# A change to a kernel

A Trainium2 kernel in raw Bass. Each change is traced through the code before it is run; then its result is given, and at the end why.

## The inputs

From the reference program:

~~~python
D_MODEL = 1024
BATCH = 1
SEQ = 256
DEPTH = 2
CHUNK = 64
HEAD_DIM = 64
N_MIXERS = 4
GROUP_WIDTH = D_MODEL // N_MIXERS
D_MIX = N_MIXERS * GROUP_WIDTH
SWA_HEADS = GROUP_WIDTH // HEAD_DIM
SWA_KV_HEADS = SWA_HEADS // 2
SWA_WINDOW = 128
SWA_WIN_CHUNKS = -(-SWA_WINDOW // CHUNK)
DSA_HEADS = GROUP_WIDTH // HEAD_DIM
DSA_Q_RANK = D_MODEL // 8
IDX_HEADS = 4
IDX_DIM = 32
DSA_TOPK = 256
DSA_QBLOCK = 128
MLSTM_HEADS = GROUP_WIDTH // HEAD_DIM
MLSTM_CONV = 4
S5_GROUP_CH = 16
S5_GROUPS = GROUP_WIDTH // S5_GROUP_CH
S5_STATE = 64
D_FF = 2816
N_SUB = 3
ALPHA = (2 * DEPTH) ** 0.25
BETA = (8 * DEPTH) ** -0.25
LN_EPS = 1e-5
NEG_INF = -1e30
N_SOFTMAX_HEADS = SWA_HEADS + DSA_HEADS
D_IN = sum(IN_SIZES)
kernel_name = "hybrid_chunk_causal_parallel_heads"
~~~

The reference program's inputs, by name, type and shape:

~~~text
x: float32 [1, 256, 1024]
c: float32 [1, 1024]
ada_w: float32 [2, 1024, 9216]
ada_b: float32 [2, 9216]
ln_g: float32 [2, 3, 1024]
ln_b: float32 [2, 3, 1024]
ffn_w13: float32 [2, 2, 1024, 5632]
ffn_w2: float32 [2, 2, 2816, 1024]
w_in: float32 [2, 1024, 2092]
w_out: float32 [2, 1024, 1024]
sinks: float32 [2, 4]
w_uq: float32 [2, 128, 256]
w_iq: float32 [2, 128, 128]
conv_w: float32 [2, 4, 512]
conv_b: float32 [2, 512]
ig_b: float32 [2, 4]
fg_b: float32 [2, 4]
mh_norm_g: float32 [2, 256]
lam_re: float32 [2, 16, 64]
lam_im: float32 [2, 16, 64]
log_step: float32 [2, 16]
b_re: float32 [2, 16, 64, 16]
b_im: float32 [2, 16, 64, 16]
c_re: float32 [2, 16, 16, 64]
c_im: float32 [2, 16, 16, 64]
d_skip: float32 [2, 256]
glu_w: float32 [2, 256, 256]
glu_b: float32 [2, 256]
~~~

## The kernel

This version passes the check below. Parts that the changes do not touch are left out, as marked.

~~~python
from contextlib import ExitStack
# ... lines 2 to 7 stand in the diff
AX = mybir.AxisListType.X
P = 128
D = 1024
KT = D // P
T = 256
DEPTH = 2
D_FF = 2816
CW = 256
CHUNKS = D_FF // CW
PAIRS = CHUNKS // 2
MIX_CHUNKS = 6
GPL = 2 * CHUNKS + MIX_CHUNKS
G_MIX = CHUNKS
G_FFN2 = CHUNKS + MIX_CHUNKS
HD = 64
H = 4
N_SUB = 3
# ... lines 25 to 48 left out
LOADS = [2] * CHUNKS + [len(p) for p in MIX_PIECES] + [2] * CHUNKS
LOADS_PER_LAYER = [sum(LOADS[s::2]) for s in range(2)]
LOADS_BEFORE = [sum(LOADS[g % 2:g:2]) for g in range(GPL)]
R_LNG, R_LNB, R_CW, R_CB, R_MHG, R_DS, R_GB, R_LR, R_LI, ROWS = 0, 24, 48, 64, 68, 70, 72, 74, 82, 90
# ... lines 53 to 59 stand in the diff
          d_skip, glu_w, glu_b, out):
# ... lines 61 to 68 stand in the diff
            return sems[name]
        w_in_ring = [sb(f"w_in_ring{s}", [P, KT, 512]) for s in range(2)]
        w_out_ring = [sb(f"w_out_ring{s}", [P, 2, D]) for s in range(2)]
        arena = sb("arena", [P, 6144])
        ada_ring = [arena[:, s * 2304:(s + 1) * 2304].rearrange("p (t n) -> p t n", n=CW) for s in range(2)]
        h_ring = arena[:, 4608:5632].rearrange("p (s n) -> p s n", n=T)
# ... lines 75 to 80 left out
        uT = sb("uT", [P, KT, T])
# ... lines 82 to 101 left out
        mod_a = sb("mod_a", [P, N_SUB, 8])
        mod_b = sb("mod_b", [P, N_SUB, 8])
# ... lines 104 to 118 left out
        iq_sb = sb("iq_sb", [P, P])
# ... lines 120 to 138 stand in the diff
        hs, hn = (work_flat[:, 1536 + 512 * k:2048 + 512 * k].rearrange("p (t h e) -> p t h e", t=2, h=H) for k in range(2))
# ... lines 140 to 146 stand in the diff
             "den", "rden", "k1", "k2", "k_re", "k3", "k4", "k_im", "r0"])}
# ... lines 148 to 154 left out
        def settle(eng):
# ... lines 156 to 161 stand in the diff
            return l * (ADA_PER_LAYER // 2) + (ADA_FIRST // 2 + n // 2) + it_uses
        @block.sync
        def _(sp):
            sp.dma_start(c_sb[:, :], c.rearrange("o (p t) -> p (o t)", t=8)).then_inc(sem("c_loaded"), 16)
            sp.wait_ge(sem("pad_zeroed"), 2)
            def load_ada(l, slot, layer, column, use, wait):
                if wait:
                    settle(sp)
                    sp.wait_ge(sem("acc_step"), use * 16 + (8 * slot - 8))
                sp.dma_start(ada_ring[slot][:, 0:8, :],
                             ada_w[layer, :, column].rearrange("o (p t) n -> p (o t) n", t=8)
                             ).then_inc(sem(f"ada_loaded{slot}"), 16)
                sp.dma_start(ada_ring[slot][0:1, 8, :], ada_b[layer, column]
                             ).then_inc(sem(f"ada_loaded{slot}"), 16)
            for n in range(ADA_FIRST):
                load_ada(0, n % 2, slice(0, 1), slice(n * CW, (n + 1) * CW), n // 2, n >= 2)
# ... lines 178 to 184 stand in the diff
                    cols = bass.ds(column + off, CW)
# ... lines 186 to 191 stand in the diff
                             ffn_w2[bass.ds(l, 1), f, bass.ds(column, CW), :].rearrange("o (t p) n -> p (o t) n", p=P)
                             ).then_inc(sem(f"w_out_loaded{slot}"), 16)
            def load_ln(l, s):
                for k, src in enumerate((ln_g, ln_b)):
                    sp.dma_start(ln_bc[:, k, :], src[bass.ds(l, 1), s, :].to_broadcast([P, D])
                                 ).then_inc(sem("ln_bc_loaded"), 16)
            with sp.Fori(0, DEPTH) as l:
                L = bass.ds(l, 1)
# ... lines 200 to 213 left out
                for k, src in enumerate((b_re, b_im)):
                    sp.dma_start(b_raw[:, k, :, :], src[L].rearrange("o (i two) p c -> (two p) (o i) c", two=2)).then_inc(pl, 16)
                for k, src in enumerate((c_re, c_im)):
                    for rep in range(2):
                        sp.dma_start(c_blk[:, k, :, rep * 64:(rep + 1) * 64],
                                     src[L].rearrange("o (t g) c p -> (g c) (o t) p", t=2)).then_inc(pl, 16)
                sp.dma_start(glu_sb[:, :, :], glu_w[L].rearrange("o (t p) n -> p (o t) n", p=P)).then_inc(pl, 16)
                sp.dma_start(uq_sb[:, :], w_uq[bass.ds(l, 1)].rearrange("o p n -> p (o n)")).then_inc(pl, 16)
                sp.dma_start(iq_sb[:, :], w_iq[bass.ds(l, 1)].rearrange("o p n -> p (o n)")).then_inc(pl, 16)
                for k in range(2):
# ... lines 224 to 242 stand in the diff
                    sp.wait_ge(sem(f"w_in_used{slot}"), ring_use(l, g) + 1)
                    waited(sp)
                    for dst, src, w in MIX_PIECES[m]:
                        sp.dma_start(w_in_ring[slot][:, :, dst:dst + w],
                                     w_in[L, :, src:src + w].rearrange("o (t p) n -> p (o t) n", p=P)
                                     ).then_inc(sem(f"w_in_loaded{slot}"), 16)
                def load_mix_out(m):
                    g = G_MIX + m
                    slot = g % 2
                    sp.wait_ge(sem(f"w_out_used{slot}"), ring_use(l, g) + 1)
                    waited(sp)
                    t0, tn = OUT_TILES[m][0], len(OUT_TILES[m])
                    sp.dma_start(w_out_ring[slot][:, 0:tn, :],
                                 w_out[L, t0 * P:(t0 + tn) * P, :].rearrange("o (t p) n -> p (o t) n", p=P)
                                 ).then_inc(sem(f"w_out_loaded{slot}"), 16)
                for m in range(2):
                    load_mix_in(m)
                for m in range(2):
# ... lines 261 to 288 stand in the diff
                sp.dma_start(out[0, tt * P:(tt + 1) * P, :], x_sb[:, tt, :]).then_inc(sem("out_stored"), 16)
            sp.wait_ge(sem("out_stored"), 32)
        @block.tensor
        def _(pe):
            for s in range(2):
# ... lines 294 to 299 stand in the diff
                for a in range(2):
# ... lines 301 to 312 left out
            def spread_gate(n):
                for hf in range(2):
                    pe.wait_ge(sem("diag_ready"), n * 2 + (hf + 1))
                    if hf == 1:
                        pe.wait_ge(sem("gate_ready"), n * 2 + hf)
                    pe.matmul(PS[:, 7, :], ones[:, :], diag, start=True, stop=True).then_inc(sem("gate_spread"), 1)
# ... lines 319 to 345 stand in the diff
            def release_out(slot):
                pe.drain().then_inc(sem(f"w_out_used{slot}"), 1)
            def ada_sum(before, n, groups):
                pe.wait_ge(sem("acc_step"), before * 8 + 8)
                if n == 0 and groups is not None:
                    pe.wait_ge(sem("mod_ready"), groups)
                ada_cols(n % 2, n)
# ... lines 353 to 356 left out
            pe.wait_ge(sem("block_mask_ready"), 1)
            pe.wait_ge(sem("mod_ready"), 3)
            turn(x_sb, 0, None)
            with pe.Fori(0, DEPTH) as l:
                pe.wait_ge(sem("params_loaded"), (l + 1) * (16 * PARAM_DMAS))
                pe.wait_ge(sem("uT_act"), l * 12 + 4)
                pe.wait_ge(sem("uT_dve"), l * 12 + 4)
# ... lines 364 to 376 stand in the diff
                for k in range(2):
# ... lines 378 to 383 left out
                for k in range(2):
# ... lines 385 to 395 stand in the diff
                pe.wait_ge(sem("uT_act"), l * 12 + 8)
                pe.wait_ge(sem("uT_dve"), l * 12 + 8)
# ... lines 398 to 440 left out
                def half(h):
# ... lines 442 to 539 left out
                def y_chunk(m):
                    g = G_MIX + m
                    pe.wait_ge(sem(f"w_out_loaded{g % 2}"), ring_use(l, g) * 16 + 16)
                    for k, kt in enumerate(OUT_TILES[m]):
                        for b in range(4):
                            tt, hf = b // 2, b % 2
# ... lines 546 to 580 left out
                mm.then_inc(sem("hn_turned"), 1)
# ... lines 582 to 586 left out
                pe.wait_ge(sem("uT_act"), l * 12 + 12)
# ... lines 588 to 606 stand in the diff
        @block.vector
        def _(v):
            v.sem_inc(sem("h_done"), 2)
# ... lines 610 to 612 left out
            for h in range(H):
                v.scalar_tensor_tensor(bias_a[:, h, :], dist[:, :], -SLOPES_A[h], mask_a, ALU.mult, ALU.add
                                       ).then_inc(sem("bias_a_ready"), 1)
            v.wait_ge(sem("mask_turned"), 1)
            v.tensor_copy(block_mask[:, :], PS[:, 4, 0:P]).then_inc(sem("block_mask_ready"), 1)
# ... lines 618 to 621 left out
            def ada_chunk(slot, loaded, n, first=False):
                v.wait_ge(sem(f"ada_loaded{slot}"), loaded)
                if not first:
                    v.wait_ge(sem("ada_summed"), n - 1)
                w = ada_ring[slot]
                for t in range(8):
                    if t:
                        v.wait_ge(sem("acc_step"), n * 8 + t)
                    ins = v.scalar_tensor_tensor(acc[slot][:, :], w[:, t, :], cs[:, t:t + 1],
                                                 w[:, 8, :] if t == 0 else acc[slot][:, :], ALU.mult, ALU.add)
                    ins.then_inc(sem("acc_step"), 1)
            def mod_cols(dst, width, summed):
                v.wait_ge(sem("ada_summed"), summed)
                v.tensor_copy(mod[:, dst], PS[:, 6, 0:width]).then_inc(sem("mod_ready"), 1)
            def mod_ab(s, lng, n, mods):
                v.wait_ge(sem("mod_ready"), mods)
                sh, scl = mod[:, 24 * s:24 * s + 8], mod[:, 24 * s + 8:24 * s + 16]
                if lng is None:
                    v.tensor_scalar(mod_a[:, s, :], scl, 1.0, None, ALU.add).then_inc(sem("mod_step"), 1)
                    v.tensor_copy(mod_b[:, s, :], sh).then_inc(sem("mod_step"), 1)
                    v.tensor_copy(t8, sh).then_inc(sem("mod_step"), 1)
                else:
                    g, b = prm[:, R_LNG + 8 * lng:R_LNG + 8 * lng + 8], prm[:, R_LNB + 8 * lng:R_LNB + 8 * lng + 8]
                    v.scalar_tensor_tensor(mod_a[:, s, :], scl, 1.0, g, ALU.add, ALU.mult).then_inc(sem("mod_step"), 1)
                    v.wait_ge(sem("mod_step"), n * 3)
# ... lines 647 to 660 stand in the diff
                    k = 24 * s + 16 + 4 * hf
                    v.tensor_tensor(diag.rearrange("p (a b) -> p a b", a=4), ident[:, :].unsqueeze(1).to_broadcast([P, 4, P]),
                                    mod[:, k:k + 4].unsqueeze(2).to_broadcast([P, 4, P]), ALU.mult
                                    ).then_inc(sem("diag_ready"), 1)
# ... lines 665 to 671 stand in the diff
                v.wait_ge(sem("x_ready"), n * 2 + 2)
                for tt in range(2):
                    for hf in range(2):
                        b = 2 * tt + hf
# ... lines 676 to 699 left out
            v.sem_inc(sem("y_read"), 4)
            v.wait_ge(sem("cs_ready"), 1)
            for gr in range(3):
                for n in range(4):
                    k = 4 * gr + n
# ... lines 705 to 712 stand in the diff
# ... lines 713 to 746 left out
                s5(v.tensor_tensor(S5["k3"], S5["k3"], S5["k4"], ALU.subtract))
# ... lines 748 to 755 stand in the diff
                s5(v.tensor_tensor(bt[3], b_raw[:, 0, :, :], kim, ALU.mult))
                for two_ in range(2):
                    ph = slice(64 * two_, 64 * two_ + 64)
                    v.tensor_tensor(b_blk[ph, 0, :, 16 * two_:16 * two_ + 16], bt[0][ph], bt[1][ph], ALU.subtract
# ... lines 760 to 766 left out
# ... lines 767 to 792 stand in the diff
# ... lines 793 to 795 left out
                    tl = slice(2 * b, 2 * b + 2)
# ... lines 797 to 809 left out
                def s5_rotate_out(b):
# ... lines 811 to 814 left out
                    tl = slice(2 * b, 2 * b + 2)
                    v.tensor_tensor(tiles2(tmp[0]), st_re[:, tl, :], cos_t[:, tl, :], ALU.mult)
# ... lines 817 to 823 stand in the diff
                s5_rotate_in(2)
# ... lines 825 to 831 stand in the diff
# ... lines 832 to 836 left out
                v.tensor_tensor(rows[:, 2, :], rows[:, 0, :], bsum, ALU.subtract).then_inc(sem("r_row_ready"), 1)
# ... lines 838 to 842 left out
                v.scalar_tensor_tensor(rows[:, 3, :], bsum, -1.0, gmx, ALU.mult, ALU.subtract).then_inc(sem("rows_ready"), 1)
# ... lines 844 to 909 left out
                v.wait_ge(sem("bias_a_ready"), 4)
# ... lines 911 to 970 left out
                v.tensor_tensor(hs8, hs8, over_e(mu), ALU.subtract).then_inc(sem("hn_step"), 1)
# ... lines 972 to 979 left out
                v.wait_ge(sem("hn_turned"), l + 1)
                v.wait_ge(sem("sig_ready"), l + 1)
# ... lines 982 to 1025 stand in the diff
                a.activation(S5["rho"], S5["lrdt"], ACT.Exp)
                a.wait_ge(sem("angle_ready"), l + 1)
                a.activation(S5["sin"], S5["r0"], ACT.Sin)
# ... lines 1029 to 1039 stand in the diff
                    a.wait_ge(sem("z_ready"), l * NZ + (n + 1))
                    return PS[:, 4 + n % 4, 0:T]
                def z_copy(n, dst, w=T):
                    a.activation(dst, z_in(n)[:, 0:w], ACT.Copy).then_inc(sem("z_read"), 1)
                z_copy(0, udT[:, 0, :])
# ... lines 1045 to 1050 left out
                a.wait_ge(sem("ln_bc_used"), l * 3 + 2)
# ... lines 1052 to 1111 left out
                for t in range(2):
                    ins = a.activation(tmp[2][:, t * T:(t + 1) * T], PS[:, 7, t * T:(t + 1) * T], ACT.Tanh, scale=0.25,
                                       bias=gb_half[:, t:t + 1])
                ins.then_inc(sem("glu_tanh"), 1)
                a.wait_ge(sem("oa_ready"), l + 1)
                a.activation(oT[:, 0:2, :].rearrange("p a b -> p (a b)"), PS[:, 4, :], ACT.Copy).then_inc(sem("oa_read"), 1)
# ... lines 1118 to 1120 left out
                a.activation(work[0][:, :, :], work[0][:, :, :], ACT.Exp).then_inc(sem("w_exp"), 1)
# ... lines 1122 to 1136 stand in the diff
                g.memset(ada_ring[s][:, 8, :], 0.0).then_inc(sem("pad_zeroed"), 1)
# ... lines 1138 to 1143 left out
            g.memset(work[0][:, 0, 0:P], 0.0).then_inc(sem("const_step"), 1)
# ... lines 1145 to 1164 left out
            g.sem_inc(sem("ln_bc_used"), 1)
            g.wait_ge(sem("x_loaded"), 32)
            g.sem_inc(sem("x_ready"), 2)
            def residual(l, s):
# ... lines 1169 to 1179 left out
                g.wait_ge(sem("x_ready"), n * 2 + 4)
# ... lines 1181 to 1206 stand in the diff
# ... lines 1207 to 1209 left out
                    g.tensor_tensor(st_im[:, tl, :], st_im[:, tl, :], t_im, ALU.subtract).then_inc(sem("rotated_in"), 1)
                for b in range(4):
                    tl = slice(2 * b, 2 * b + 2)
                    g.wait_ge(sem("rotating_out"), l * 4 + (b + 1))
                    t4 = [tmp[q].rearrange("p (a b) -> p a b", a=2) for q in range(4)]
                    g.tensor_tensor(st_re[:, tl, :], t4[0], t4[1], ALU.subtract).then_inc(sem("rotated_out"), 1)
                    g.tensor_tensor(st_im[:, tl, :], t4[2], t4[3], ALU.add).then_inc(sem("rotated_out"), 1)
# ... lines 1217 to 1254 left out
~~~

## The check

Each version is built for the chip and then run in the instruction-level simulator with its race detector on. The run must end, and the outputs must be finite and agree with the reference within bounds. A version can fail by a data race, a semaphore race, a deadlock, NaN or inf, wrong values, a read of memory that it has not written, or a refusal by the build. The simulator fills memory that was never written with NaN and refuses most reads of bytes that still belong to an earlier tile.

## Change 1, to the kernel above

~~~diff
--- before.py
+++ after.py
@@ -2,6 +2,7 @@
 import concourse.bass as bass
 from concourse import mybir
 F32 = mybir.dt.float32
+F32R = mybir.dt.float32r
 BF16 = mybir.dt.bfloat16
 ALU = mybir.AluOpType
 ACT = mybir.ActivationFunctionType
@@ -53,7 +54,10 @@
 PARAM_DMAS = 24
 ADA_FIRST = 12
 ADA_PER_LAYER = 36
+ADA_FFN1 = 20
+MODS = 9
 TURN_ORDER = [0, 1, 4, 5, 2, 3, 6, 7]
+ROT_STEPS = 54
 NZ = 24
 def trunk(nc, x, c, ada_w, ada_b, ln_g, ln_b, ffn_w13, ffn_w2, w_in, w_out, sinks, w_uq, w_iq,
           conv_w, conv_b, ig_b, fg_b, mh_norm_g, lam_re, lam_im, log_step, b_re, b_im, c_re, c_im,
@@ -61,8 +65,11 @@
     ctx = ExitStack()
     with ctx:
         def sb(name, shape, dt=F32):
+            offset[name] = (nc.sbuf_base + 31) // 32 * 32
             return ctx.enter_context(nc.sbuf_tensor(name, shape, dt))
-        sems = {}
+        def over(name, of, shape, skip=0):
+            return nc.alloc_sbuf_tensor_at(name, shape, F32R, offset=offset[of] + 4 * skip)
+        sems, offset = {}, {}
         def sem(name):
             if name not in sems:
                 sems[name] = ctx.enter_context(nc.semaphore(name))
@@ -120,19 +127,21 @@
         sinks_sb = sb("sinks_sb", [P, 2, H])
         gate_bias = sb("gate_bias", [H, 2])
         s5p = sb("s5p", [P, 24, 8])
-        udT = sb("udT", [P, 2, T])
-        kiT = sb("kiT", [P, T])
-        cqT = sb("cqT", [P, T])
-        kbT = sb("kbT", [P, T])
-        qiT = sb("qiT", [P, T])
-        qbT = sb("qbT", [P, 2, T])
-        qaT = sb("qaT", [P, 2, T])
-        kaT = sb("kaT", [P, 2, T])
+        uT_lo = sb("uT_lo", [P, KT, T])
+        udT, qbT = uT_lo[:, 0:2, :], uT_lo[:, 2:4, :]
+        kiT, cqT, kbT, qiT = (uT_lo[:, 4 + k, :] for k in range(4))
+        rot_flat = sb("rot_flat", [P, 8 * T])
+        qaT, kaT, qkT = (rot_flat[:, a * T:b * T].rearrange("p (t n) -> p t n", n=T) for a, b in ((0, 2), (2, 4), (4, 8)))
         tokv = sb("tokv", [P, 2, 196])
         vaug = sb("vaug", [P, 2, H, 65])
-        qkT = sb("qkT", [P, 4, T])
         sig_o = sb("sig_o", [P, 2, T])
         work_flat = sb("work_flat", [P, 4 * H * 384])
+        w_in_hi = [over(f"w_in_hi{ft}", "work_flat", [P, KT, 2, P], 2048 * ft) for ft in range(2)]
+        w_out_hi = [over(f"w_out_hi{ft}", "work_flat", [P, D], 4096 + D * ft) for ft in range(2)]
+        w_in_lo = [over(f"w_in_lo{s}", f"w_in_ring{s}", [P, KT, 512]) for s in range(2)]
+        w_out_lo = [over(f"w_out_lo{s}", f"w_out_ring{s}", [P, 2, D]) for s in range(2)]
+        h_parts = over("h_parts", "arena", [P, 4, T], 4608)
+        u_hi, u_lo = over("u_hi", "uT", [P, KT, T]), over("u_lo", "uT_lo", [P, KT, T])
         work = [work_flat[:, k * 1536:(k + 1) * 1536].rearrange("p (h n) -> p h n", h=H) for k in range(4)]
         mask_a = work_flat[:, 1536:1920]
         qk_tanh = work_flat[:, 1536:2560]
@@ -140,7 +149,7 @@
         sc = sb("sc", [P, 384])
         m8 = sb("m8", [P, 2, 8])
         small = sb("small", [P, 32, 8])
-        diag = work_flat[:, 5376:5888]
+        diag = sig_o[:, :, :].rearrange("p t n -> p (t n)")
         PS = ctx.enter_context(nc.psum_tensor("PS", [P, 8, 512], F32))
         S5 = {n: s5p[:, k, :] for k, n in enumerate(
             ["dt", "th", "lrdt", "rho", "n", "r", "sin", "sinh", "sh2", "cos", "a_re", "a_im", "am1", "t1", "t2",
@@ -156,6 +165,13 @@
             eng.wait_ge(sem("const_step"), 1)
         def waited(eng):
             eng.sem_inc(sem("waits_passed"), 1)
+        def w_in_tile(ring, slot, ft):
+            return ring[slot][:, :, :].rearrange("p k (h f c) -> p k h f c", h=2, f=2)[:, :, :, ft, :]
+        def ff_tile(l, f, it, j):
+            return l * 44 + it * 4 + (22 * f + 2 * j)
+        def in_loads(l, f, it, j):
+            g = (0, G_FFN2)[f] + j % 2
+            return 16 * (l * LOADS_PER_LAYER[g % 2] + it * 2 + (LOADS_BEFORE[g] + 2 + 2 * (j // 2)))
         def ring_use(l, g, it=0):
             return l * (GPL // 2) + (g // 2 + it)
         def ada_use(l, n, it_uses=0):
@@ -178,7 +194,7 @@
                 if n == 1:
                     for tt in range(2):
                         sp.dma_start(x_sb[:, tt, :], x[0, tt * P:(tt + 1) * P, :]).then_inc(sem("x_loaded"), 16)
-            def load_ffn(l, f, g, slot, column, use):
+            def load_ffn_in(l, f, slot, column, use):
                 sp.wait_ge(sem(f"w_in_used{slot}"), use + 1)
                 waited(sp)
                 for half, off in ((0, 0), (1, D_FF)):
@@ -186,6 +202,7 @@
                     sp.dma_start(w_in_ring[slot][:, :, half * CW:(half + 1) * CW],
                                  ffn_w13[bass.ds(l, 1), f, :, cols].rearrange("o (t p) n -> p (o t) n", p=P)
                                  ).then_inc(sem(f"w_in_loaded{slot}"), 16)
+            def load_ffn_out(l, f, slot, column, use):
                 sp.wait_ge(sem(f"w_out_used{slot}"), use + 1)
                 waited(sp)
                 sp.dma_start(w_out_ring[slot][:, :, :],
@@ -224,19 +241,18 @@
                     sp.dma_start(sinks_sb[:, k, :], sinks[L].to_broadcast([P, H])).then_inc(pl, 16)
                 for k, src in enumerate((ig_b, fg_b)):
                     sp.dma_start(gate_bias[:, k:k + 1], src[L].rearrange("o h -> h o")).then_inc(pl, 16)
-                settle(sp)
-                sp.wait_ge(sem("ln_bc_used"), l * 3 + 1)
-                load_ln(l, 0)
+                load_ffn_in(l, 0, 0, 0, ring_use(l, 0))
+                load_ffn_out(l, 0, 0, 0, ring_use(l, 0))
                 with sp.Fori(0, PAIRS) as it:
                     for j in range(2):
-                        load_ffn(l, 0, j, j, it * 2 * CW + j * CW, ring_use(l, 0, it))
                         for a in range(2):
                             load_ada(l, a, L, bass.ds(3 * D + it * D + (2 * j + a) * CW, CW),
                                      ada_use(l, 0, it * 2 + j), True)
-                load_ffn(l, 0, 10, 0, 10 * CW, ring_use(l, 10))
-                for n in range(4):
-                    load_ada(l, n % 2, L, slice(3 * D + 5 * D + n * CW, 3 * D + 5 * D + (n + 1) * CW),
-                             ada_use(l, 20 + n), True)
+                        load_ffn_in(l, 0, 1 - j, it * 2 * CW + (j + 1) * CW, ring_use(l, j + 1, it))
+                        load_ffn_out(l, 0, 1 - j, it * 2 * CW + (j + 1) * CW, ring_use(l, j + 1, it))
+                sp.wait_ge(sem("ln_bc_used"), l * 3 + 1)
+                waited(sp)
+                load_ln(l, 0)
                 def load_mix_in(m):
                     g = G_MIX + m
                     slot = g % 2
@@ -261,28 +277,35 @@
                     load_mix_out(m)
                 for m in range(2, MIX_CHUNKS):
                     load_mix_in(m)
+                slot2 = G_FFN2 % 2
+                load_ffn_in(l, 1, slot2, 0, ring_use(l, G_FFN2))
                 for m in range(2, MIX_CHUNKS):
                     load_mix_out(m)
                 sp.wait_ge(sem("cols_turned"), l + 1)
+                waited(sp)
                 sp.wait_ge(sem("g_spread"), l + 1)
                 waited(sp)
                 sp.wait_ge(sem("conv_step"), l * 16 + 16)
                 waited(sp)
                 load_ln(l, 1)
+                load_ffn_out(l, 1, slot2, 0, ring_use(l, G_FFN2))
                 sp.wait_ge(sem("pad_zeroed"), l * 2 + 4)
                 waited(sp)
-                with sp.Fori(0, PAIRS) as it:
+                def load_pair(it, ada):
                     for j in range(2):
-                        slot = (G_FFN2 + j) % 2
-                        load_ffn(l, 1, G_FFN2 + j, slot, it * 2 * CW + j * CW, ring_use(l, G_FFN2 + j, it))
-                        load_ada(l, j, slice(DEPTH - 1, DEPTH), bass.ds(it * 2 * CW + j * CW, CW),
-                                 ada_use(l, 24, it), True)
-                load_ffn(l, 1, G_FFN2 + 10, 1, 10 * CW, ring_use(l, G_FFN2 + 10))
-                for n in range(2):
-                    load_ada(l, n, slice(DEPTH - 1, DEPTH), slice(10 * CW + n * CW, 11 * CW + n * CW),
-                             ada_use(l, 34 + n), True)
-                settle(sp)
+                        if ada is not None:
+                            layer, column, use = ada
+                            for a in range(2):
+                                load_ada(l, a, layer, bass.ds(column + (2 * j + a) * CW, CW), use(j), True)
+                        g = G_FFN2 + j + 1
+                        load_ffn_in(l, 1, g % 2, it * 2 * CW + (j + 1) * CW, ring_use(l, g, it))
+                        load_ffn_out(l, 1, g % 2, it * 2 * CW + (j + 1) * CW, ring_use(l, g, it))
+                load_pair(0, (L, 8 * D, lambda j: ada_use(l, ADA_FFN1 + 2 * j)))
+                with sp.Fori(0, 3) as it:
+                    load_pair(it + 1, (slice(DEPTH - 1, DEPTH), it * D, lambda j: ada_use(l, ADA_FFN1 + 4 + 2 * j, it * 2)))
+                load_pair(4, None)
                 sp.wait_ge(sem("ln_bc_used"), l * 3 + 3)
+                waited(sp)
                 load_ln(l, 2)
             for tt in range(2):
                 sp.wait_ge(sem("x_ready"), 2 * N_SUB * DEPTH + 1 + tt)
@@ -294,6 +317,7 @@
                 pe.sem_inc(sem(f"w_in_used{s}"), 1)
                 pe.sem_inc(sem(f"w_out_used{s}"), 1)
             pe.sem_inc(sem("mixer_params_used"), 1)
+            pe.sem_inc(sem("ag_ready"), 2)
             pe.wait_ge(sem("const_step"), 10)
             pe.transpose(PS[:, 4, 0:P], work[0][:, 0, 0:P], ident[:, :]).then_inc(sem("mask_turned"), 1)
             def ada_cols(chunk, base):
@@ -319,27 +343,33 @@
             def seed_y():
                 for b in range(4):
                     pe.matmul(PS[:, b, :], zeros_bf[0:1, 0:P], zeros_bf[0:1, :], start=True, stop=False)
-            def ffn_chunk(l, f, slot, loads, use, tile, last):
-                pe.wait_ge(sem(f"w_in_loaded{slot}"), loads)
+            def ffn_chunk(slot, tile, last):
                 for ft in range(2):
+                    pe.wait_ge(sem("w_in_split"), tile + (ft + 1))
                     pe.wait_ge(sem("h_done"), tile + (ft + 1))
+                    lo = w_in_tile(w_in_lo, slot, ft)
                     for half in range(2):
                         for kt in range(KT):
-                            mm = pe.matmul(PS[:, 4 + ft, half * T:(half + 1) * T],
-                                           w_in_ring[slot][:, kt, half * CW + ft * P:half * CW + (ft + 1) * P],
-                                           uT[:, kt, :], start=(kt == 0), stop=(kt == KT - 1))
+                            hi = w_in_hi[ft][:, kt, half, :]
+                            y = PS[:, 4 + ft, half * T:(half + 1) * T]
+                            pe.matmul(y, hi, u_hi[:, kt, :], start=(kt == 0), stop=False)
+                            pe.matmul(y, hi, u_lo[:, kt, :], start=False, stop=False)
+                            mm = pe.matmul(y, lo[:, kt, half, :], u_hi[:, kt, :], start=False, stop=(kt == KT - 1))
                     mm.then_inc(sem("ag_ready"), 1)
-                pe.wait_ge(sem(f"w_out_loaded{slot}"), use * 16 + 16)
                 for ft in range(2):
+                    pe.wait_ge(sem("w_out_split"), tile + (ft + 1))
                     pe.wait_ge(sem("h_done"), tile + (ft + 3))
                     for tt in range(2):
                         for hf in range(2):
-                            mm = pe.matmul(PS[:, 2 * tt + hf, :], h_ring[:, ft, tt * P:(tt + 1) * P],
-                                            w_out_ring[slot][:, ft, hf * 512:(hf + 1) * 512],
-                                            start=False, stop=(last and ft == 1))
+                            tok, cols = slice(tt * P, (tt + 1) * P), slice(hf * 512, (hf + 1) * 512)
+                            h_hi, h_lo = h_parts[:, 2 + ft, tok], h_parts[:, ft, tok]
+                            y = PS[:, 2 * tt + hf, :]
+                            mm = pe.matmul(y, h_hi, w_out_hi[ft][:, cols], start=False, stop=False)
                             if (ft, tt, hf) == (0, 0, 0):
                                 mm.then_inc(sem(f"w_in_used{slot}"), 1)
-                            elif last and ft == 1:
+                            pe.matmul(y, h_hi, w_out_lo[slot][:, ft, cols], start=False, stop=False)
+                            mm = pe.matmul(y, h_lo, w_out_hi[ft][:, cols], start=False, stop=(last and ft == 1))
+                            if last and ft == 1:
                                 mm.then_inc(sem("y_ready"), 1)
                             elif (ft, tt, hf) == (1, 1, 1):
                                 mm.then_inc(sem(f"w_out_used{slot}"), 1)
@@ -364,13 +394,13 @@
                 pe.transpose(PS[:, 4, 0:ROWS], prow[:, :], ident[0:ROWS, 0:ROWS]).then_inc(sem("prm_turned"), 1)
                 pe.wait_ge(sem("prm_ready"), l + 1)
                 pe.wait_ge(sem("y_read"), l * 12 + 4)
+                pe.wait_ge(sem("uT_split"), l * 8 + 4)
                 seed_y()
                 with pe.Fori(0, PAIRS) as it:
                     for j in range(2):
-                        ffn_chunk(l, 0, j, 16 * (l * LOADS_PER_LAYER[j] + 2 + it * 2), ring_use(l, 0, it),
-                                  l * 44 + it * 4 + 2 * j, False)
+                        ffn_chunk(j, ff_tile(l, 0, it, j), False)
                         for n in (2 * j, 2 * j + 1):
-                            ada_sum(l * 36 + it * 4 + (12 + n), n, l * 12 + it + 3)
+                            ada_sum(l * 36 + it * 4 + (12 + n), n, l * MODS + it + 3)
                 spread_gate(l * 3)
                 pe.wait_ge(sem("b_blk_ready"), l * 4 + 4)
                 pe.wait_ge(sem("gate_ready"), l * 6 + 2)
@@ -385,11 +415,9 @@
                     for t in range(2):
                         mm = pe.transpose(PS[:, 7, (2 * k + t) * P:(2 * k + t + 1) * P], c_blk[:, k, t, :], ident[:, :])
                 mm.then_inc(sem("c_turned"), 1)
-                ffn_chunk(l, 0, 0, 16 * (l * LOADS_PER_LAYER[0] + 12), ring_use(l, 10), l * 44 + 20, True)
+                ffn_chunk(0, ff_tile(l, 0, PAIRS, 0), True)
                 release_out(0)
-                for n in range(4):
-                    ada_sum(l * 36 + (32 + n), n, l * 12 + 8)
-                pe.wait_ge(sem("mod_ready"), l * 12 + 9)
+                pe.wait_ge(sem("mod_ready"), l * MODS + 8)
                 pe.wait_ge(sem("h_done"), l * 44 + 24)
                 pe.wait_ge(sem("cT_ready"), l + 1)
                 turn(xn, l, 0)
@@ -588,19 +616,21 @@
                 pe.wait_ge(sem("uT_dve"), l * 12 + 12)
                 pe.wait_ge(sem("y_read"), l * 12 + 12)
                 seed_y()
-                with pe.Fori(0, PAIRS) as it:
+                pe.wait_ge(sem("uT_split"), l * 8 + 8)
+                def ffn_pair(it, group):
                     for j in range(2):
-                        g = G_FFN2 + j
-                        ffn_chunk(l, 1, g % 2, 16 * (l * LOADS_PER_LAYER[g % 2] + (LOADS_BEFORE[g] + 2) + it * 2),
-                                  ring_use(l, g, it), l * 44 + (22 + 2 * j) + it * 4, False)
-                        ada_sum(l * 36 + it * 2 + (36 + j), j, l * 12 + it + 9)
+                        ffn_chunk((G_FFN2 + j) % 2, ff_tile(l, 1, it, j), False)
+                        if group is not None:
+                            for n in (2 * j, 2 * j + 1):
+                                ada_sum(l * 36 + group * 4 + (12 + ADA_FFN1 + n), n, l * MODS + group + 8)
+                ffn_pair(0, 0)
+                with pe.Fori(0, 3) as it:
+                    ffn_pair(it + 1, it + 1)
+                ffn_pair(4, None)
                 spread_gate(l * 3 + 2)
-                g = G_FFN2 + 10
-                ffn_chunk(l, 1, 1, 16 * (l * LOADS_PER_LAYER[1] + (LOADS_BEFORE[g] + 2)), ring_use(l, g), l * 44 + 42, True)
+                ffn_chunk(1, ff_tile(l, 1, PAIRS, 0), True)
                 release_out(1)
-                for n in range(2):
-                    ada_sum(l * 36 + (46 + n), n, l * 12 + 14)
-                pe.wait_ge(sem("mod_ready"), l * 12 + 15)
+                pe.wait_ge(sem("mod_ready"), l * MODS + 12)
                 pe.wait_ge(sem("h_done"), l * 44 + 46)
                 pe.wait_ge(sem("gate_ready"), l * 6 + 6)
                 turn(xn, l, 2)
@@ -647,14 +677,30 @@
                     v.scalar_tensor_tensor(t8, scl, 1.0, b, ALU.add, ALU.mult).then_inc(sem("mod_step"), 1)
                     v.wait_ge(sem("mod_step"), n * 3 + 2)
                     v.tensor_tensor(mod_b[:, s, :], t8, sh, ALU.add).then_inc(sem("mod_step"), 1)
-            def evac_uT(s, turned, ab):
+            def evac_uT(s, turned, ab, split=None):
+                dst = uT if split is None else uT_lo
                 v.wait_ge(sem("mod_step"), ab * 3)
                 for j in range(4, KT):
                     if j % 2 == 0:
                         v.wait_ge(sem("x_turned"), turned + (TURN_ORDER.index(j + 1) + 1))
-                    v.tensor_scalar(uT[:, j, :], PS[:, 4 + j // 2, (j % 2) * T:(j % 2 + 1) * T], mod_a[:, s, j:j + 1], mod_b[:, s, j:j + 1],
+                    v.tensor_scalar(dst[:, j, :], PS[:, 4 + j // 2, (j % 2) * T:(j % 2 + 1) * T], mod_a[:, s, j:j + 1], mod_b[:, s, j:j + 1],
                                     ALU.mult, ALU.add).then_inc(sem("uT_dve"), 1)
-            def gate_diag(s, n):
+                if split is None:
+                    return
+                v.wait_ge(sem("uT_dve"), turned // 2 + 4)
+                for k in (2, 3):
+                    two = slice(2 * k, 2 * k + 2)
+                    v.tensor_copy(u_hi[:, two, :], uT_lo[:, two, :]).then_inc(sem("uT_high_dve"), 1)
+                for k in (0, 2, 1, 3):
+                    two = slice(2 * k, 2 * k + 2)
+                    if k < 2:
+                        v.wait_ge(sem("uT_high_act"), split * 2 + (k + 1))
+                    else:
+                        v.wait_ge(sem("uT_high_dve"), split * 2 + (k - 1))
+                    v.tensor_tensor(u_lo[:, two, :], uT_lo[:, two, :], u_hi[:, two, :].bitcast(F32), ALU.subtract
+                                    ).then_inc(sem("uT_split"), 1)
+            def gate_diag(s, n, mods):
+                v.wait_ge(sem("mod_ready"), mods)
                 for hf in range(2):
                     if hf:
                         v.wait_ge(sem("gate_spread"), n * 2 + 1)
@@ -665,7 +711,30 @@
             def ffn_tile(ft, tile):
                 v.wait_ge(sem("silu_ready"), tile + (ft + 1))
                 v.tensor_tensor(h_ring[:, ft, :], silu_ring[:, ft, :], PS[:, 4 + ft, T:2 * T], ALU.mult
+                                ).then_inc(sem("h_step"), 1)
+                v.wait_ge(sem("h_step"), tile * 2 + (2 * ft + 1))
+                v.tensor_copy(h_parts[:, 2 + ft, :], h_ring[:, ft, :]).then_inc(sem("h_step"), 1)
+                v.wait_ge(sem("h_step"), tile * 2 + (2 * ft + 2))
+                v.tensor_tensor(h_parts[:, ft, :], h_ring[:, ft, :], h_parts[:, 2 + ft, :].bitcast(F32), ALU.subtract
                                 ).then_inc(sem("h_done"), 1)
+            def w_in_low(slot, ft, tile):
+                v.wait_ge(sem("w_in_high"), tile + 1)
+                v.tensor_tensor(w_in_tile(w_in_lo, slot, ft), w_in_tile(w_in_ring, slot, ft), w_in_hi[ft][:, :, :, :].bitcast(F32),
+                                ALU.subtract).then_inc(sem("w_in_split"), 1)
+            def w_out_low(slot, ft, tile):
+                v.wait_ge(sem("w_out_high"), tile + 1)
+                v.tensor_tensor(w_out_lo[slot][:, ft, :], w_out_ring[slot][:, ft, :], w_out_hi[ft][:, :].bitcast(F32), ALU.subtract
+                                ).then_inc(sem("w_out_split"), 1)
+            def ffn_chunk(slot, tile, ada, more):
+                for ft in range(2):
+                    w_out_low(slot, ft, tile + ft)
+                for ft in range(2):
+                    if ada is not None:
+                        n, use = ada
+                        ada_chunk(ft, 32 * (use + 1), n + ft)
+                    ffn_tile(ft, tile)
+                    if more:
+                        w_in_low(1 - slot, ft, tile + (2 + ft))
             def deepnorm(l, s):
                 n = l * 3 + s
                 v.wait_ge(sem("gate_ready"), n * 2 + 2)
@@ -705,8 +774,10 @@
                     ada_chunk(n % 2, 32 * (k // 2 + 1), k, first=k < 2)
                 mod_cols(slice(8 * gr, 8 * gr + 8), 8, 4 * gr + 4)
             mod_ab(0, None, 0, 3)
-            evac_uT(0, 0, 1)
+            evac_uT(0, 0, 1, 0)
             with v.Fori(0, DEPTH) as l:
+                for ft in range(2):
+                    w_in_low(0, ft, ff_tile(l, 0, 0, 0) + ft)
                 v.wait_ge(sem("prm_turned"), l + 1)
                 v.tensor_copy(prm[:, :], PS[:, 4, 0:ROWS]).then_inc(sem("prm_ready"), 1)
                 v.wait_ge(sem("prm_ready"), l + 1)
@@ -748,8 +819,7 @@
                 s5(v.tensor_tensor(S5["k_im"], S5["k3"], S5["rden"], ALU.mult))
                 kre = S5["k_re"].unsqueeze(2).to_broadcast([P, 8, 16])
                 kim = S5["k_im"].unsqueeze(2).to_broadcast([P, 8, 16])
-                bt = [work[3][:, 0, k * P:(k + 1) * P].rearrange("p (i c) -> p i c", c=16) for k in range(3)] + \
-                     [work[3][:, 1, 0:P].rearrange("p (i c) -> p i c", c=16)]
+                bt = [diag[:, k * P:(k + 1) * P].rearrange("p (i c) -> p i c", c=16) for k in range(4)]
                 s5(v.tensor_tensor(bt[0], b_raw[:, 0, :, :], kre, ALU.mult))
                 s5(v.tensor_tensor(bt[1], b_raw[:, 1, :, :], kim, ALU.mult))
                 s5(v.tensor_tensor(bt[2], b_raw[:, 1, :, :], kre, ALU.mult))
@@ -767,26 +837,20 @@
                 assert step[0] == STEPS
                 with v.Fori(0, PAIRS) as it:
                     for j in range(2):
-                        for ft in range(2):
-                            ffn_tile(ft, l * 44 + it * 4 + 2 * j)
-                            n = 2 * j + ft
-                            ada_chunk(ft, 32 * (ada_use(l, 0, it * 2 + j) + 1), l * 36 + it * 4 + (12 + n))
+                        ffn_chunk(j, ff_tile(l, 0, it, j),
+                                  (l * 36 + it * 4 + (12 + 2 * j), ada_use(l, 0, it * 2 + j)), True)
                     mod_cols(bass.ds(24 + it * 8, 8), 8, l * 36 + it * 4 + 16)
-                gate_diag(0, l * 3)
+                gate_diag(0, l * 3, l * MODS + 3)
                 v.wait_ge(sem("bb_turned"), l + 1)
                 v.tensor_copy(bbT[:, :, :, :].rearrange("p a b c -> p (a b c)"), PS[:, 7, :]).then_inc(sem("bbT_ready"), 1)
                 v.wait_ge(sem("c_turned"), l + 1)
                 v.tensor_copy(cT[:, :, :, :].rearrange("p a b c -> p (a b c)"), PS[:, 7, :]).then_inc(sem("cT_ready"), 1)
-                for ft in range(2):
-                    ffn_tile(ft, l * 44 + 20)
-                    for n in (2 * ft, 2 * ft + 1):
-                        ada_chunk(n % 2, 32 * (ada_use(l, 20 + n) + 1), l * 36 + (32 + n))
-                mod_cols(slice(64, 72), 8, l * 36 + 36)
-                mod_ab(1, 0, l * 3 + 1, l * 12 + 9)
-                mod_ab(2, 1, l * 3 + 2, l * 12 + 9)
+                ffn_chunk(0, ff_tile(l, 0, PAIRS, 0), None, False)
+                mod_ab(1, 0, l * 3 + 1, l * MODS + 8)
+                mod_ab(2, 1, l * 3 + 2, l * MODS + 8)
                 deepnorm(l, 0)
                 evac_uT(1, l * 24 + 8, l * 3 + 2)
-                gate_diag(1, l * 3 + 1)
+                gate_diag(1, l * 3 + 1, l * MODS + 6)
                 def tiles2(ap):
                     return ap.rearrange("p (a b) -> p a b", a=2)
                 def s5_rotate_in(b):
@@ -817,7 +881,7 @@
                     v.tensor_tensor(tiles2(tmp[1]), st_im[:, tl, :], sin_t[:, tl, :], ALU.mult)
                     v.tensor_tensor(tiles2(tmp[2]), st_re[:, tl, :], sin_t[:, tl, :], ALU.mult)
                     v.tensor_tensor(tiles2(tmp[3]), st_im[:, tl, :], cos_t[:, tl, :], ALU.mult).then_inc(sem("rotating_out"), 1)
-                v.wait_ge(sem("rot_step"), l * 48 + 48)
+                v.wait_ge(sem("rot_step"), (l + 1) * ROT_STEPS)
                 s5_rotate_in(0)
                 s5_rotate_in(1)
                 s5_scan(0)
@@ -825,7 +889,6 @@
                 s5_scan(1)
                 s5_rotate_in(3)
                 s5_scan(2)
-                v.wait_ge(sem("gate_spread"), l * 6 + 4)
                 v.wait_ge(sem("ln_f_ready"), l + 1)
                 lf, bsum, gmx = (work[3][0:H, k, 0:T] for k in (1, 2, 3))
                 v.scalar_tensor_tensor(lf, rows[:, 1, :], 0.0, lf, ALU.min, ALU.subtract).then_inc(sem("lf_ready"), 1)
@@ -982,44 +1045,76 @@
                 for t in range(2):
                     v.scalar_tensor_tensor(oT[:, 4 + t, :], PS[:, 6, t * T:(t + 1) * T], col(R_MHG, t), sig_o[:, t, :],
                                            ALU.mult, ALU.mult).then_inc(sem("oc_ready"), 1)
+                for ft in range(2):
+                    w_in_low(G_FFN2 % 2, ft, ff_tile(l, 1, 0, 0) + ft)
                 deepnorm(l, 1)
-                evac_uT(2, l * 24 + 16, l * 3 + 3)
-                with v.Fori(0, PAIRS) as it:
+                evac_uT(2, l * 24 + 16, l * 3 + 3, l * 2 + 1)
+                def ffn_pair(it, group):
                     for j in range(2):
-                        ffn_tile(0, l * 44 + it * 4 + (22 + 2 * j))
-                        ada_chunk(j, 32 * (ada_use(l, 24, it) + 1), l * 36 + it * 2 + (36 + j))
-                        ffn_tile(1, l * 44 + it * 4 + (22 + 2 * j))
-                    mod_cols(bass.ds(it * 4, 4), 4, l * 36 + it * 2 + 38)
-                gate_diag(2, l * 3 + 2)
-                for ft in range(2):
-                    ffn_tile(ft, l * 44 + 42)
-                    ada_chunk(ft, 32 * (ada_use(l, 34 + ft) + 1), l * 36 + (46 + ft))
-                mod_cols(slice(20, 24), 4, l * 36 + 48)
-                mod_ab(0, 2, l * 3 + 3, l * 12 + 15)
+                        ffn_chunk((G_FFN2 + j) % 2, ff_tile(l, 1, it, j), None if group is None else
+                                  (l * 36 + group * 4 + (12 + ADA_FFN1 + 2 * j), ada_use(l, ADA_FFN1 + 2 * j, group * 2)), True)
+                ffn_pair(0, 0)
+                mod_cols(slice(64, 72), 8, l * 36 + (16 + ADA_FFN1))
+                with v.Fori(0, 3) as it:
+                    ffn_pair(it + 1, it + 1)
+                    mod_cols(bass.ds(it * 8, 8), 8, l * 36 + it * 4 + (20 + ADA_FFN1))
+                ffn_pair(4, None)
+                gate_diag(2, l * 3 + 2, l * MODS + 9)
+                ffn_chunk(1, ff_tile(l, 1, PAIRS, 0), None, False)
+                mod_ab(0, 2, l * 3 + 3, l * MODS + 12)
                 deepnorm(l, 2)
-                evac_uT(0, l * 24 + 24, l * 3 + 4)
+                evac_uT(0, l * 24 + 24, l * 3 + 4, l * 2 + 2)
         @block.scalar
         def _(a):
             a.wait_ge(sem("c_loaded"), 16)
             a.activation(cs[:, :], c_sb[:, :], ACT.Silu).then_inc(sem("cs_ready"), 1)
-            def evac_uT(s, turned, ab):
+            def evac_uT(s, turned, ab, split=None):
+                dst = uT if split is None else uT_lo
                 a.wait_ge(sem("mod_step"), ab * 3)
                 for j in range(4):
                     if j % 2 == 0:
                         a.wait_ge(sem("x_turned"), turned + (TURN_ORDER.index(j + 1) + 1))
-                    a.activation(uT[:, j, :], PS[:, 4 + j // 2, (j % 2) * T:(j % 2 + 1) * T], ACT.Identity, bias=mod_b[:, s, j:j + 1],
+                    a.activation(dst[:, j, :], PS[:, 4 + j // 2, (j % 2) * T:(j % 2 + 1) * T], ACT.Identity, bias=mod_b[:, s, j:j + 1],
                                  scale=mod_a[:, s, j:j + 1]).then_inc(sem("uT_act"), 1)
+                if split is None:
+                    return
+                for k in (0, 1):
+                    two = slice(2 * k, 2 * k + 2)
+                    a.wait_ge(sem("uT_act"), turned // 2 + (2 * k + 2))
+                    a.activation(u_hi[:, two, :], uT_lo[:, two, :], ACT.Copy).then_inc(sem("uT_high_act"), 1)
             def copy_gate(n, factor):
                 for hf in range(2):
                     a.wait_ge(sem("gate_spread"), n * 2 + (hf + 1))
                     a.activation(gate_bc[:, hf * 512:(hf + 1) * 512], PS[:, 7, :], ACT.Copy, scale=factor
                                  ).then_inc(sem("gate_ready"), 1)
             def silu_tile(ft, tile):
-                a.wait_ge(sem("ag_ready"), tile + (ft + 1))
+                a.wait_ge(sem("ag_ready"), tile + (ft + 3))
                 a.wait_ge(sem("h_done"), tile + (ft + 1))
                 a.activation(silu_ring[:, ft, :], PS[:, 4 + ft, 0:T], ACT.Silu).then_inc(sem("silu_ready"), 1)
-            evac_uT(0, 0, 1)
+            def w_in_high(slot, ft, tile):
+                a.wait_ge(sem("ag_ready"), tile + 1)
+                a.activation(w_in_hi[ft][:, :, :, :], w_in_tile(w_in_ring, slot, ft), ACT.Copy).then_inc(sem("w_in_high"), 1)
+            def ffn_chunk(l, f, it, j, more):
+                g = (0, G_FFN2)[f] + j
+                slot = g % 2
+                tile = ff_tile(l, f, it, j)
+                a.wait_ge(sem(f"w_out_loaded{slot}"), ring_use(l, g, it) * 16 + 16)
+                a.wait_ge(sem(f"w_out_used{1 - slot}"), ring_use(l, g - 1, it) + 2)
+                for ft in range(2):
+                    a.activation(w_out_hi[ft][:, :], w_out_ring[slot][:, ft, :], ACT.Copy).then_inc(sem("w_out_high"), 1)
+                for ft in range(2):
+                    silu_tile(ft, tile)
+                    if more:
+                        if ft == 0:
+                            a.wait_ge(sem(f"w_in_loaded{1 - slot}"), in_loads(l, f, it, j + 1))
+                        w_in_high(1 - slot, ft, tile + (2 + ft))
+            a.wait_ge(sem("bias_a_ready"), 4)
+            a.wait_ge(sem("block_mask_ready"), 1)
+            evac_uT(0, 0, 1, 0)
             with a.Fori(0, DEPTH) as l:
+                a.wait_ge(sem("w_in_loaded0"), in_loads(l, 0, 0, 0))
+                for ft in range(2):
+                    w_in_high(0, ft, ff_tile(l, 0, 0, 0) + ft)
                 a.wait_ge(sem("prm_ready"), l + 1)
                 a.activation(S5["dt"], log_dt[:, :], ACT.Exp).then_inc(sem("dt_ready"), 1)
                 a.wait_ge(sem("lrdt_ready"), l + 1)
@@ -1029,11 +1124,9 @@
                 a.activation(S5["sinh"], S5["r0"], ACT.Sin, scale=0.5).then_inc(sem("sin_ready"), 1)
                 with a.Fori(0, PAIRS) as it:
                     for j in range(2):
-                        for ft in range(2):
-                            silu_tile(ft, l * 44 + it * 4 + 2 * j)
+                        ffn_chunk(l, 0, it, j, True)
                 copy_gate(l * 3, 0.5)
-                for ft in range(2):
-                    silu_tile(ft, l * 44 + 20)
+                ffn_chunk(l, 0, PAIRS, 0, False)
                 evac_uT(1, l * 24 + 8, l * 3 + 2)
                 copy_gate(l * 3 + 1, 1.0)
                 def z_in(n):
@@ -1122,15 +1215,17 @@
                 a.wait_ge(sem("num_ready"), l + 1)
                 a.activation(heads(den), PS[:, 4:6, 0:260].rearrange("p t (h e) -> p t h e", h=H)[:, :, :, 64], ACT.Abs
                              ).then_inc(sem("den_ready"), 1)
-                evac_uT(2, l * 24 + 16, l * 3 + 3)
+                a.wait_ge(sem("hn_turned"), l + 1)
+                a.wait_ge(sem(f"w_in_loaded{G_FFN2 % 2}"), in_loads(l, 1, 0, 0))
+                for ft in range(2):
+                    w_in_high(G_FFN2 % 2, ft, ff_tile(l, 1, 0, 0) + ft)
+                evac_uT(2, l * 24 + 16, l * 3 + 3, l * 2 + 1)
                 with a.Fori(0, PAIRS) as it:
                     for j in range(2):
-                        for ft in range(2):
-                            silu_tile(ft, l * 44 + it * 4 + (22 + 2 * j))
+                        ffn_chunk(l, 1, it, j, True)
                 copy_gate(l * 3 + 2, 0.5)
-                for ft in range(2):
-                    silu_tile(ft, l * 44 + 42)
-                evac_uT(0, l * 24 + 24, l * 3 + 4)
+                ffn_chunk(l, 1, PAIRS, 0, False)
+                evac_uT(0, l * 24 + 24, l * 3 + 4, l * 2 + 2)
         @block.gpsimd
         def _(g):
             for s in range(2):
@@ -1181,26 +1276,22 @@
                 g.sem_inc(sem("ln_bc_used"), 1)
             with g.Fori(0, DEPTH) as l:
                 g.wait_ge(sem("rot_start"), l * 2 + 4)
-                m = 1
-                k = 0
-                while m < T:
-                    w = min(m, T - 1 - m)
-                    lo = slice(1, 1 + w)
-                    hi = slice(m + 1, m + 1 + w)
-                    t4 = [work_flat[:, 1024 * q:1024 * q + 8 * w].rearrange("p (i n) -> p i n", i=8) for q in range(4)]
+                steps = [(m, 1, m) for m in (1, 2, 4, 8, 16, 32, 64)] + [(P, 1, 64), (P, 65, 63)]
+                for k, (m, first, w) in enumerate(steps):
+                    lo = slice(first, first + w)
+                    hi = slice(m + first, m + first + w)
+                    t4 = [rot_flat[:, 512 * q:512 * q + 8 * w].rearrange("p (i n) -> p i n", i=8) for q in range(4)]
                     cm = cos_t[:, :, m:m + 1].to_broadcast([P, 8, w])
                     sm = sin_t[:, :, m:m + 1].to_broadcast([P, 8, w])
                     if k:
-                        g.wait_ge(sem("rot_step"), l * 48 + 6 * k)
+                        g.wait_ge(sem("rot_step"), l * ROT_STEPS + 6 * k)
                     g.tensor_tensor(t4[0], cos_t[:, :, lo], cm, ALU.mult).then_inc(sem("rot_step"), 1)
                     g.tensor_tensor(t4[1], sin_t[:, :, lo], sm, ALU.mult).then_inc(sem("rot_step"), 1)
                     g.tensor_tensor(t4[2], sin_t[:, :, lo], cm, ALU.mult).then_inc(sem("rot_step"), 1)
                     g.tensor_tensor(t4[3], cos_t[:, :, lo], sm, ALU.mult).then_inc(sem("rot_step"), 1)
-                    g.wait_ge(sem("rot_step"), l * 48 + (6 * k + 4))
+                    g.wait_ge(sem("rot_step"), l * ROT_STEPS + (6 * k + 4))
                     g.tensor_tensor(cos_t[:, :, hi], t4[0], t4[1], ALU.subtract).then_inc(sem("rot_step"), 1)
                     g.tensor_tensor(sin_t[:, :, hi], t4[2], t4[3], ALU.add).then_inc(sem("rot_step"), 1)
-                    k += 1
-                    m *= 2
                 residual(l, 0)
                 for b in range(4):
                     tl = slice(2 * b, 2 * b + 2)
~~~

### Trace

1. Hunks in order.
   - Constants: `F32R`, `MODS = 9`, `ROT_STEPS = 54`. Helper `over` aliases F32R tensors at recorded offsets.
   - Buffers: `uT_lo` holds udT, qbT, kiT, cqT, kbT, qiT; `rot_flat` holds qaT, kaT, qkT; `w_in_hi`/`w_out_hi` lie on `work_flat`; `*_lo` lie on the rings; `h_parts` lies on the arena; `diag` moves to `sig_o`.
   - SP: `load_ffn` is split in two and runs one chunk ahead; the ada schedule becomes 20 + 16 chunks; `load_ln` moves.
   - PE: `ag_ready` is seeded with 2; three F32R matmuls replace each F32 one; ada groups are regrouped.
   - DVE: low parts, the split of uT, `ffn_chunk`, bt in `diag`, one `gate_spread` wait removed.
   - ACT: high parts, `ffn_chunk`, start waits.
   - Pool: nine rotation steps in `rot_flat`.

2. Space and extents. The old separate buffers took 2+1+1+1+1+2+2+2+4 = 16 T columns; the new ones take 8T + 8T = 16T. `w_in_hi` is 2·2048 columns at 0..4095, `w_out_hi` 2·1024 at 4096..6143, and `work_flat` is 6144. `h_parts` is 1024 columns at 4608..5631, exactly `h_ring`. All fit.

3. Operands. The stationary slices are 128 contiguous columns. The moving ones are 256 or 512, within one bank. Both sides of each matmul are F32R and PSUM is fp32. Every part is written through an F32R view, and the low part subtracts the stored high part through `.bitcast(F32)`. Only lo·lo is dropped, which is small. Whether the builder wants more of F32R, the Trainium skill does not say.

4. Does h lose data in place? `ffn_tile` writes `h_ring[ft]`, waits `h_step` ≥ 2·tile+2ft+1, copies high to slot 2+ft, waits +2, then writes low over slot ft and raises `h_done`. For tile 0, ft 1 the waits are 3 and 4, after two steps of ft 0. The next chunk's write follows `silu_ready`, hence `ag_ready`, hence PE's first half of the later chunk; the skill's TensorE page says MATMULs complete in program order, so the old h reads are over.

5. `ag_ready` with seed 2. Silu for tile T waits T+3, which is 2 + (T+1) completions. `w_in_high` for T waits T+1, meaning tile T−2 is finished; T=2 waits 3, T=22 waits 23, T=44 waits 45. DVE's reads of the same high buffer precede `w_in_split`, on which PE waited. The buffer is free.

6. w_out reuse. ACT waits `w_out_used{1-slot}` ≥ ring_use(l, g−1, it)+2. For g=0, l=0, it=0 that is −1+2 = 1, the seed. At it=1: 2, chunk 1 finished. For g=17: 8+2 = 10, mixer g=16 finished. At l=1, g=0: 15, the seed plus 14 uses of slot 1, the last by `release_out(1)`. The increment sits on the third matmul of (1,1,1), and `w_in_used` at (0,0,0) follows the whole first half. Both are sound.

7. Loads. `in_loads` for j=2 returns to the first slot with +2 pieces: FFN1 it=0 gives 16·4 = 64. At it=4, j=1, SP loads column 4·512+512 = 2560 = 10·256, use l·14+5, and ACT waits for 16·12 pieces in layer 0. PE's removed load waits are replaced by load → high → low → `*_split`.

8. Could the prefetch deadlock? For chunk 0, SP's ada use 6 needs `acc_step` ≥ 88 of 96, then chunk 1 loads before use 7 needs 104. DVE reaches chunk 12's ada without chunk 2. Chunk 2 needs `w_in_used0` ≥ 2, which PE raises after `h_done`, needing chunk 0, chunk 0's `w_out_split` and chunk 12's ada. No cycle there. The FFN2 prefetch waits for slot 1's g=15 before `load_mix_out(2)`; PE's order of those mixer chunks is left out, so no fault can be drawn from it.

9. Ada counts. 12 + 36l; FFN1 uses 20, FFN2 4 + 12 = 16. DVE use for group 1, j=0: l·18+6+10+2 = l·18+18; SP: 6+12 = l·18+18. `mod_cols` waits: first FFN2 l·36+36, loop l·36+40+4it, last l·36+48. `mod_ready`: 3 before, then 5 and 4 per layer. `mod_ab(1)`, `mod_ab(2)` read up to column 64 at l·9+8; gate 2 reads 64..71 at l·9+9; `mod_ab(0)` waits l·9+12. All match.

10. Split of uT. Initial waits: `uT_dve` ≥ 4, `uT_act` ≥ 2 and 4. FFN2 l=0: turned 16 gives 12. Low writes for k<2 wait on ACT's copies, so ACT never reads overwritten columns. PE waits `uT_split` 4, 8, then 12 at l=1. `turned // 2` divides a loop expression, with no printed precedent; the refusal risk stays open.

11. `diag` on `sig_o`. Was the removed `gate_spread` wait needed? It guarded `work[3]`, where diag used to live. Now `gate_diag(1)` fills sig_o, and ACT passes both spreads in `copy_gate(l * 3 + 1, 1.0)` before its mixer copies. The line that writes sig_o is left out. `gate_diag(2)` follows DVE's own sig_o read, with DVE's waits on PE in `deepnorm(l, 1)` between. bt uses `diag` after `deepnorm(l-1,2)` had seen `gate_ready`, so PE's read is past.

12. Work region. In layer 0 ACT waits `bias_a_ready` 4 and `block_mask_ready` 1, covering mask_a and the PE mask read. Before FFN2 it waits `hn_turned`, PE's read of hn. Mixer writers follow `deepnorm(l, 0)`, which follows the FFN1 matmuls. Deepnorm's scratch placement is left out.

13. Rotation. Steps 1..64 fill 2..128; (128,1,64) fills 129..192; (128,65,63) fills 193..255. Nine steps of six make 54, and 8·64 = 512 columns fit each quarter. Pool's residual follows, so qaT is written afterwards, through rstd_ready, xn_ready and the turn.

14. Weighing. No printed line yields a race, a wrong count or a cycle. The riskiest access is ACT's write of `w_in_hi` over `work_flat` before FFN2, closed by `a.wait_ge(sem("hn_turned"), l + 1)`. Builder treatment of F32R aliases and of `//`, and left-out mixer lines, keep some risk. The forecast is that the version passes.

Verdict before the run: it passes the check (chance of passing: 77 in 100).

### Result

The version passed the check.

## Why change 1 passed

A near version was refused by the build:

~~~text
AssertionError: SBUF tensor w_in_lo0_53 offset=16481 not aligned to 32
  line 1342, in kernel: trunk(nc, *args)
  line 141, in trunk: w_in_lo = [over(f"w_in_lo{s}", f"w_in_ring{s}", [P, KT, 512]) for s in range(2)]
  line 71, in over: return nc.alloc_sbuf_tensor_at(name, shape, F32R, offset=offset[of] + 4 * skip)
~~~

From that version to this one:

~~~diff
--- before.py
+++ after.py
@@ -66,5 +66,5 @@
     with ctx:
         def sb(name, shape, dt=F32):
-            offset[name] = nc.sbuf_base
+            offset[name] = (nc.sbuf_base + 31) // 32 * 32
             return ctx.enter_context(nc.sbuf_tensor(name, shape, dt))
         def over(name, of, shape, skip=0):
@@ -395,6 +395,6 @@
                 pe.wait_ge(sem("prm_ready"), l + 1)
                 pe.wait_ge(sem("y_read"), l * 12 + 4)
+                pe.wait_ge(sem("uT_split"), l * 8 + 4)
                 seed_y()
-                pe.wait_ge(sem("uT_split"), l * 8 + 4)
                 with pe.Fori(0, PAIRS) as it:
                     for j in range(2):
@@ -700,5 +700,6 @@
                     v.tensor_tensor(u_lo[:, two, :], uT_lo[:, two, :], u_hi[:, two, :].bitcast(F32), ALU.subtract
                                     ).then_inc(sem("uT_split"), 1)
-            def gate_diag(s, n):
+            def gate_diag(s, n, mods):
+                v.wait_ge(sem("mod_ready"), mods)
                 for hf in range(2):
                     if hf:
@@ -840,5 +841,5 @@
                                   (l * 36 + it * 4 + (12 + 2 * j), ada_use(l, 0, it * 2 + j)), True)
                     mod_cols(bass.ds(24 + it * 8, 8), 8, l * 36 + it * 4 + 16)
-                gate_diag(0, l * 3)
+                gate_diag(0, l * 3, l * MODS + 3)
                 v.wait_ge(sem("bb_turned"), l + 1)
                 v.tensor_copy(bbT[:, :, :, :].rearrange("p a b c -> p (a b c)"), PS[:, 7, :]).then_inc(sem("bbT_ready"), 1)
@@ -850,5 +851,5 @@
                 deepnorm(l, 0)
                 evac_uT(1, l * 24 + 8, l * 3 + 2)
-                gate_diag(1, l * 3 + 1)
+                gate_diag(1, l * 3 + 1, l * MODS + 6)
                 def tiles2(ap):
                     return ap.rearrange("p (a b) -> p a b", a=2)
@@ -1059,5 +1060,5 @@
                     mod_cols(bass.ds(it * 8, 8), 8, l * 36 + it * 4 + (20 + ADA_FFN1))
                 ffn_pair(4, None)
-                gate_diag(2, l * 3 + 2)
+                gate_diag(2, l * 3 + 2, l * MODS + 9)
                 ffn_chunk(1, ff_tile(l, 1, PAIRS, 0), None, False)
                 mod_ab(0, 2, l * 3 + 3, l * MODS + 12)
~~~

The change lays F32R tensors over named buffers at recorded addresses. The place most easily broken is the recorded address itself. It is kept right by `offset[name] = (nc.sbuf_base + 31) // 32 * 32`, read by `offset=offset[of] + 4 * skip`.

The near version recorded `nc.sbuf_base` raw. Its build stopped at the first tensor of `w_in_lo` with `offset=16481 not aligned to 32`. Since 16481 = 515·32 + 1, the refusal follows; the new line gives 16512 = 516·32. The rule that a placed SBUF tensor must start at a multiple of 32 comes from the message.

The skips add 4·2048·ft, 4·4096, 4·1024·ft and 4·4608 bytes, all multiples of 32, so only the recorded base could break it. That `nc.sbuf_tensor` places the named buffer at the same rounded address is likely: the passing values support it, and no printed line shows it.

The near version also lacked the `mod_ready` wait in `gate_diag` and had `seed_y()` before the `uT_split` wait. The build stopped first, so neither difference was tested (not run).

On a chip. No chip run of this version is shown, and a pass in the simulator leaves that open.

The trace in hindsight. The forecast was right, but no step reached the place where the near version broke. Step 1 named "aliases F32R tensors at recorded offsets" and step 2 closed with "All fit", which concerns extents; neither tested the rounding to 32 or whether the alias starts where its buffer does. The pass settles, for the build and simulator, step 3's doubt on F32R operands and step 10's on `turned // 2` with a loop expression. Steps 8, 11 and 12 rest partly on left-out mixer and deepnorm lines; the pass shows no fault there in the simulator.

To carry over. When a change places a tensor over another by a recorded allocator base, check that the record is rounded as the build demands (here to 32 bytes), that every skip keeps the alignment, and that the buffer itself starts at that rounded address.
